# A change to a kernel

A Trainium2 kernel in Tile for eight cores. Each change is traced through the code before it is run; then its result is given, and at the end why.

## The inputs

From the reference program:

~~~python
D_MODEL = 1024
BATCH = 1
SEQ = 2048
DEPTH = 1
CHUNK = 64
D_MIX = D_MODEL
EPS = 1e-5
NEG = -1e30
F_FLOOR = 1e-6
A_DK = 128
A_DV = 128
A_WIDTH = D_MIX // 2
A_HEADS = A_WIDTH // A_DV
A_CHUNK = 16
POOL_WINDOWS = (2, 4, 8, 16)
B_GROUPS = 4
B_WIDTH = D_MIX // 4
B_GDIM = B_WIDTH // B_GROUPS
C_WIDTH = D_MIX - A_WIDTH - B_WIDTH
C_HEAD_DIM = 64
C_Q_HEADS = C_WIDTH // C_HEAD_DIM
C_KV_HEADS = 2
C_KV_WIDTH = C_KV_HEADS * C_HEAD_DIM
WINDOW = 128
N_PREV_CHUNKS = WINDOW // CHUNK - 1
D_IN = 3 * A_WIDTH + B_WIDTH + C_WIDTH + 2 * C_KV_WIDTH + D_MIX
ALPHA = (2.0 * DEPTH) ** 0.25
BETA = (8.0 * DEPTH) ** -0.25
kernel_name = 'hybrid_hgrn2_pool_swa_sink_deepnorm'
_drawn_inputs = setup_float32
def setup_float32(seed: int = 0) -> dict:
    key = jax.random.key(0)
    ks = jax.random.split(key, 12)
    f32 = jnp.float32
    x = jax.random.normal(ks[0], (BATCH, SEQ, D_MODEL), f32)
    w_in = jax.random.normal(ks[1], (DEPTH, D_MODEL, D_IN), f32) * D_MODEL ** -0.5
    b_in = 0.02 * jax.random.normal(ks[2], (DEPTH, D_IN), f32)
    lb_logits = 0.5 * jax.random.normal(ks[3], (DEPTH, A_WIDTH), f32)
    a_norm_gain = 1.0 + 0.05 * jax.random.normal(ks[4], (DEPTH, A_WIDTH), f32)
    pool_w = jax.random.normal(ks[5], (DEPTH, B_GROUPS, B_GDIM, B_GDIM), f32) * B_GDIM ** -0.5
    pool_scale = 1.0 + 0.05 * jax.random.normal(ks[6], (DEPTH, B_WIDTH), f32)
    attn_sinks = 0.5 * jax.random.normal(ks[7], (DEPTH, C_Q_HEADS), f32)
    w_out = jax.random.normal(ks[8], (DEPTH, D_MIX, D_MODEL), f32) * (D_MIX ** -0.5) * BETA
    b_out = 0.02 * jax.random.normal(ks[9], (DEPTH, D_MODEL), f32)
    ln_gain = 1.0 + 0.05 * jax.random.normal(ks[10], (DEPTH, D_MODEL), f32)
    ln_bias = 0.02 * jax.random.normal(ks[11], (DEPTH, D_MODEL), f32)
    return {'x': x, 'w_in': w_in, 'b_in': b_in, 'lb_logits': lb_logits,
            'a_norm_gain': a_norm_gain, 'pool_w': pool_w, 'pool_scale': pool_scale,
            'attn_sinks': attn_sinks, 'w_out': w_out, 'b_out': b_out,
            'ln_gain': ln_gain, 'ln_bias': ln_bias}
def setup_float32(seed=0):
    import zlib
    import numpy as np
    out = dict(_drawn_inputs(seed))
    spreads = {}
    factors = {'b_in': 6.34,
     'a_norm_gain': 5.684,
     'pool_scale': 8.0,
     'attn_sinks': 8.0,
     'b_out': 3.5,
     'ln_bias': 2.835}
    for name, (base, spread) in spreads.items():
        noise = np.random.default_rng([zlib.crc32(name.encode()), seed]).standard_normal(out[name].shape)
        drawn = base * np.exp(spread * noise) if base else spread * noise
        out[name] = __import__('jax').numpy.asarray(drawn.astype(out[name].dtype))
    for name, factor in factors.items():
        out[name] = (out[name] * factor).astype(out[name].dtype)
    return out
def setup_inputs():
    return {k: jnp.asarray(v).astype(jnp.bfloat16) for k, v in setup_float32(0).items()}
~~~

## The kernel

This version passes the check below.

~~~python
from concourse import bass, mybir
from concourse.replica_groups import PhysicalAddress, get_dma_mask_from_physical, logical_to_physical_core_id
DT = mybir.dt
ALU = mybir.AluOpType
ACTF = mybir.ActivationFunctionType
AX = mybir.AxisListType
ET = mybir.EngineType
NCORE = 8
SEQ = 2048
TOK = SEQ // NCORE
HALO = 64
D = 1024
KT = D // 128
EPS = 1e-5
F_FLOOR = 1e-6
NEG = -1e30
ALPHA = 2.0 ** 0.25
OFF_Q, OFF_F, OFF_I, OFF_U, OFF_QC, OFF_KC, OFF_VC, OFF_Z = 0, 512, 1024, 1536, 1792, 2048, 2176, 2304
R_Q, R_F, R_I, R_U, R_KC, R_VC, R_Z, R_GAIN, R_PS, R_QC, NROW = 0, 4, 8, 12, 16, 17, 18, 26, 30, 32, 34
def input_shard_spec():
    return {}
def kernel(tc, ins, outs):
    nc = tc.nc
    bf, f32, i32 = DT.bfloat16, DT.float32, DT.int32
    out = outs[0]
    x = ins["x"][0]
    w_in = ins["w_in"][0].rearrange("(k p) e -> p k e", p=128)
    b_in = ins["b_in"]
    w_out = ins["w_out"][0].rearrange("(k p) e -> p k e", p=128)
    V, S, G, T, Y = nc.vector, nc.scalar, nc.gpsimd, nc.tensor, nc.sync
    pid = nc.partition_id()
    with (
        tc.sbuf_pool(name="c", bufs=1) as cp,
        tc.psum_pool(name="ps", bufs=6) as pp,
        tc.psum_pool(name="lps", bufs=2) as lp,
        tc.manual_schedule(engines={ET.PE, ET.Activation, ET.DVE, ET.Pool, ET.SP}),
    ):
        def bank(shape, dtype=f32):
            return pp.tile(shape, dtype, name="bank")
        def sb(shape, dtype, name):
            return cp.tile(shape, dtype, name=name)
        xn = sb([128, 2, D], bf, "xn")
        w = sb([128, KT, 3328], bf, "w")
        wo = sb([128, KT, D], bf, "wo")
        vrow = sb([NROW, 128], bf, "vrow")
        sinks = sb([128, 2], bf, "sinks")
        pw = sb([128, 2, 128], bf, "pw")
        lng = sb([128, D], bf, "lng")
        xh = lng[0:HALO, :]
        kn = sb([128, 8, 128], bf, "kn")
        lnb = kn[:].rearrange("p a b -> p (a b)")
        yr = sb([128, 2, 2, 512], f32, "yr")
        bout = sb([128, D], bf, "bout")
        LV = (1, 2, 4, 8, 16, 32, 64)
        KQ = sb([128, 16, 1024], bf, "KQ")
        kk, qq = KQ[:, 0, :], KQ[:, 1, :]
        Kl = {1: kk, **{2 * h: KQ[:, 2 + i, :] for i, h in enumerate(LV)}}
        Ql = {h: KQ[:, 9 + i, :] for i, h in enumerate(LV)}
        q128 = sb([128, 1024], bf, "q128")
        Ql[128] = q128[:]
        yall = sb([128, 7, 2, D], bf, "yall")
        fT = sb([128, 2048], f32, "fT")
        Tl, off = {}, 0
        for h in (1, *(2 * h for h in LV)):
            Tl[h] = fT[:, off:off + 1024 // h]
            off += 1024 // h
        def load_w(a, b, q=None, ks=slice(None)):
            return (q or Y).dma_start(out=w[:, ks, a:b], in_=w_in[:, ks, a:b])
        load_w(OFF_F, OFF_F + 256, S, slice(0, 4))
        for tt in range(2):
            Y.dma_start(out=xn[:, tt, :], in_=x[bass.ds(pid * TOK + tt * 128, 128), :])
        load_w(OFF_F, OFF_F + 256, Y, slice(4, 8))
        load_w(OFF_F + 256, OFF_F + 512)
        rows = lambda v: v.rearrange("(a b) -> a b", b=128)
        S.dma_start(out=vrow[0:26, :], in_=rows(b_in[0, :]))
        S.dma_start(out=vrow[R_GAIN:R_GAIN + 4, :], in_=rows(ins["a_norm_gain"][0, :]))
        S.dma_start(out=vrow[R_PS:R_PS + 2, :], in_=rows(ins["pool_scale"][0, :]))
        S.dma_start(
            out=vrow[R_QC:R_QC + 2, :].rearrange("g (k d) -> g k d", k=2),
            in_=b_in[0, OFF_QC:OFF_QC + 256].rearrange("(k g d) -> g k d", k=2, g=2),
        )
        load_w(OFF_I, OFF_I + 256)
        load_w(OFF_I + 256, OFF_I + 512)
        load_w(OFF_Q, OFF_Q + 256)
        Y.dma_start(out=xh, in_=x[bass.ds((pid * TOK + (SEQ - HALO)) % SEQ, HALO), :])
        load_w(OFF_Q + 256, OFF_Q + 512)
        G.memset(pw[:], 0.0)
        for half in range(2):
            r = half * 64
            Y.dma_start(
                out=pw[r:r + 64, :, r:r + 64],
                in_=ins["pool_w"][0].rearrange("(t h) i o -> h i t o", h=2)[half],
            )
        Y.dma_start(out=bout[:], in_=ins["b_out"][0, :].partition_broadcast(128))
        load_w(OFF_KC, OFF_Z)
        for g in range(2):
            for kv in range(2):
                d0, s0 = OFF_QC + g * 128 + kv * 64, OFF_QC + kv * 128 + g * 64
                Y.dma_start(out=w[:, :, d0:d0 + 64], in_=w_in[:, :, s0:s0 + 64])
        for g in range(2):
            Y.dma_start(
                out=sinks[g * 64:(g + 1) * 64, :],
                in_=ins["attn_sinks"][0, :].rearrange("(k g) -> g k", g=2)[g].partition_broadcast(64),
            )
        load_w(OFF_U, OFF_QC)
        SC = sb([128, 2, 4, 128], bf, "SC")
        V.memset(SC[:].bitcast(f32), 0.0)
        ident = sb([128, 128], bf, "ident")
        G.memset(ident[:], 0.0)
        G.affine_select(
            out=ident[:], in_=ident[:], compare_op=ALU.not_equal, fill=1.0, base=0,
            pattern=[[-1, 128]], channel_multiplier=1,
        )
        si = sb([128, 32], i32, "si")
        ti = sb([128, 32], i32, "ti")
        rk = sb([128, 8], f32, "rk")
        tpos = sb([128, 16], f32, "tpos")
        iw = sb([128, 2], f32, "iw")
        G.iota(si[:], pattern=[[0, 32]], base=0, channel_multiplier=1)
        G.iota(ti[:], pattern=[[1, 32]], base=0, channel_multiplier=0)
        G.iota(rk[:], pattern=[[1, 8]], base=0, channel_multiplier=0, allow_small_or_imprecise_dtypes=True)
        G.iota(tpos[:], pattern=[[1, 16]], base=1, channel_multiplier=0, allow_small_or_imprecise_dtypes=True)
        for g, win in enumerate((2, 4, 8, 16)):
            r = (g % 2) * 64
            G.memset(iw[r:r + 64, g // 2:g // 2 + 1], 1.0 / win)
        epst = sb([128, 1], f32, "epst")
        G.memset(epst[:], EPS)
        mhalf = sb([128, 4], f32, "mhalf")
        G.memset(mhalf[:], -0.5)
        warm_act = sb([128, 1], f32, "warm_act")
        S.activation(warm_act[:], epst[:], ACTF.Sigmoid)
        V.tensor_single_scalar(si[:], si[:], 31, op=ALU.bitwise_and)
        xo = sb([128, 32], i32, "xo")
        gt = sb([128, 32], f32, "gt")
        xm = sb([128, 32], f32, "xm")
        V.tensor_tensor(xo[:], si[:], ti[:], op=ALU.bitwise_xor)
        V.tensor_tensor(gt[:], ti[:], si[:], op=ALU.is_gt)
        V.tensor_tensor(xm[:], xo[:], gt[:], op=ALU.mult)
        deq = sb([128, 32], f32, "deq")
        V.tensor_single_scalar(deq[:], xo[:], 0.0, op=ALU.is_equal)
        masks = sb([128, 5, 32], DT.uint8, "masks")
        for j in range(5):
            V.tensor_single_scalar(masks[:, j, :], xm[:], float(2 ** j), op=ALU.is_ge)
        first = sb([128, 1], f32, "first")
        V.tensor_single_scalar(first[:], rk[:, bass.ds(pid, 1)], 0.0, op=ALU.is_equal)
        has_prev = sb([128, 1], f32, "has_prev")
        V.tensor_scalar(has_prev[:], first[:], -1.0, 1.0, op0=ALU.mult, op1=ALU.add)
        negm0 = sb([128, 1], f32, "negm0")
        V.tensor_scalar(negm0[:], first[:], NEG, None, op0=ALU.mult)
        rc = sb([128, 2, 16], f32, "rc")
        for tl in range(2):
            V.tensor_copy(rc[:, tl, :], tpos[:])
        V.reciprocal(rc[:], rc[:])
        riw = sb([128, 2], f32, "riw")
        V.reciprocal(riw[:], iw[:])
        for tl in range(2):
            V.tensor_scalar(rc[:, tl, :], rc[:, tl, :], first[:], iw[:, tl:tl + 1], op0=ALU.mult, op1=ALU.max)
            V.tensor_scalar(rc[:, tl, :], rc[:, tl, :], riw[:, tl:tl + 1], None, op0=ALU.mult)
        warm = bank([128, 512])
        for _ in range(7):
            T.matmul(warm[:], lhsT=SC[:, 0, 0, :], rhs=SC[:, 0, :, :], start=True, stop=True)
        xT = sb([128, KT, HALO + TOK], bf, "xT")
        for tt in range(2):
            c0 = HALO + tt * 128
            for half, copy in ((0, V.tensor_copy), (1, S.copy)):
                pt = bank([128, 4, 128], bf)
                for k in range(4):
                    T.transpose(pt[:, k, :], xn[:, tt, (half * 4 + k) * 128:(half * 4 + k + 1) * 128], ident[:])
                copy(xT[:, half * 4:half * 4 + 4, c0:c0 + 128], pt[:])
        xTm = xT[:, :, HALO:HALO + TOK]
        vb = sb([128, NROW], f32, "vb")
        pt = bank([128, NROW], bf)
        T.transpose(pt[:], vrow[:], ident[0:NROW, 0:NROW])
        V.tensor_copy(vb[:], pt[:])
        nvb = sb([128, 4], f32, "nvb")
        V.tensor_scalar(nvb[:], vb[:, R_F:R_F + 4], -1.0, None, op0=ALU.mult)
        def proj_T(col, dst_ps, rhs=None):
            for k in range(KT):
                T.matmul(dst_ps, lhsT=w[:, k, col:col + 128], rhs=(xTm if rhs is None else rhs)[:, k, :], start=(k == 0), stop=(k == KT - 1))
        def heads(half):
            return lambda v: v.rearrange("p (a t) -> p a t", a=2)[:, half:half + 1, :]
        def tile_of(tt):
            return lambda v: v.rearrange("p (d a t) -> p d a t", d=4, a=2)[:, :, tt, :]
        def blk(v, h, part):
            return part(v).rearrange("p d (b s j) -> p d b s j", s=2, j=h)
        def tot(h, part):
            return part(Tl[h]).rearrange("p d (b s) -> p d b s", s=2)
        def decay_level(dst, src, h, side, part, q=None):
            a, b, t_ = blk(dst, h, part), blk(src, h, part), tot(h, part)[:, :, :, 1 - side:2 - side]
            (q or G).tensor_copy(a[:, :, :, 1 - side, :], b[:, :, :, 1 - side, :])
            o, i = a[:, :, :, side, :], b[:, :, :, side, :]
            V.tensor_tensor(o, i, t_.to_broadcast(list(i.shape)), op=ALU.mult)
        def total_level(h, half):
            part = heads(half)
            V.tensor_tensor(part(Tl[2 * h]), tot(h, part)[:, :, :, 0], tot(h, part)[:, :, :, 1], op=ALU.mult)
        def clamp(half):
            c0, c1 = half * 512, (half + 1) * 512
            V.tensor_scalar(Tl[1][:, c0:c1], Tl[1][:, c0:c1], F_FLOOR, None, op0=ALU.max)
        def decay_level_pool(dst, src, h, side, part):
            a, b, t_ = blk(dst, h, part), blk(src, h, part), tot(h, part)[:, :, :, 1 - side:2 - side]
            G.tensor_copy(a[:, :, :, 1 - side, :], b[:, :, :, 1 - side, :])
            o, i = a[:, :, :, side, :], b[:, :, :, side, :]
            G.tensor_tensor(o, i, t_.to_broadcast(list(i.shape)), op=ALU.mult)
        def k_level(h, half):
            decay_level(Kl[2 * h], Kl[h], h, 0, heads(half))
        for hv in range(2):
            pss = []
            for h in (2 * hv, 2 * hv + 1):
                ps = bank([128, TOK])
                proj_T(OFF_F + h * 128, ps[:])
                S.activation(Tl[1][:, h * TOK:(h + 1) * TOK], ps[:], ACTF.Sigmoid, bias=vb[:, R_F + h:R_F + h + 1])
                pss.append(ps)
            for h in (2 * hv, 2 * hv + 1):
                S.activation(kk[:, h * TOK:(h + 1) * TOK], pss[h % 2][:], ACTF.Sigmoid, bias=nvb[:, h:h + 1], scale=-1.0)
        clamp(0)
        total_level(1, 0)
        total_level(2, 0)
        k_level(1, 0)
        clamp(1)
        k_level(2, 0)
        for i, h in enumerate(LV):
            if 4 * h <= 64:
                total_level(4 * h, 0)
            total_level(h, 1)
            if 4 * h <= 64:
                k_level(4 * h, 0)
            k_level(h, 1)
        F128 = sb([128, 8], f32, "F128")
        V.tensor_copy(F128[:], Tl[128])
        F2 = F128[:].rearrange("p (h t) -> p h t", t=2)
        k128 = Kl[128]
        va = sb([128, 2, 512], bf, "va")
        for tt in range(2):
            ps = bank([128, 512])
            for j in range(4):
                T.matmul(
                    ps[:, j * 128:(j + 1) * 128], lhsT=ident[0:NROW, R_I + j:R_I + j + 1].to_broadcast([NROW, 128]), rhs=vrow[:],
                    start=(j == 0), stop=False,
                )
            for k in range(KT):
                T.matmul(ps[:], lhsT=xT[:, k, HALO + tt * 128:HALO + (tt + 1) * 128], rhs=w[:, k, OFF_I:OFF_I + 512], start=False, stop=(k == KT - 1))
            S.copy(va[:, tt, :], ps[:])
        def residual_scale(tt):
            S.activation(yr[:, tt].rearrange("p a b -> p (a b)"), xn[:, tt, :], ACTF.Copy, scale=ALPHA)
        def residual_bias(tt):
            yt = yr[:, tt].rearrange("p a b -> p (a b)")
            G.tensor_tensor(yt, yt, bout[:], op=ALU.add)
        residual_scale(0)
        residual_bias(0)
        S.activation(warm_act[:], epst[:], ACTF.Silu)
        groups = [list(range(8))]
        XW = 64 + 2
        mine = sb([128, 8, XW], bf, "mine")
        every = sb([128, 8, XW], bf, "every")
        Sx = sb([128, 8, 64], f32, "Sx")
        sx = sb([128, 8, 64], bf, "sx")
        S0 = sb([128, 8, 64], bf, "S0")
        V.memset(Sx[:, 0, :], 0.0)
        def q_proj(tt):
            ps = bank([128, 4, 128])
            for h in range(4):
                proj_T(OFF_Q + h * 128, ps[:, h, :], rhs=xTm[:, :, tt * 128:(tt + 1) * 128])
            return ps
        def q_silu(tt, ps):
            for h in range(4):
                S.activation(tile_of(tt)(qq)[:, h, :], ps[:, h, :], ACTF.Silu, bias=vb[:, R_Q + h:R_Q + h + 1])
        def q_first(tt):
            part = tile_of(tt)
            V.tensor_tensor(part(Ql[1]), part(qq), part(Tl[1]), op=ALU.mult)
        def q_level(h, tt, q=None):
            decay_level(Ql[2 * h], Ql[h], h, 1, tile_of(tt), q)
        npw = sb([128, 2, 128], bf, "npw")
        pws = sb([128, 2, 128], bf, "pws")
        V.tensor_scalar(npw[:], pw[:], -1.0, None, op0=ALU.mult)
        for tl in range(2):
            V.tensor_scalar(pws[:, tl, :], pw[:, tl, :], iw[:, tl:tl + 1], None, op0=ALU.mult)
        qps = q_proj(0)
        for half, copy in ((0, S.copy), (1, V.tensor_copy)):
            pt = bank([128, 4, 128], bf)
            for i in range(4):
                T.transpose(pt[:, i, :], k128[:, (half * 4 + i) * 128:(half * 4 + i + 1) * 128], ident[:])
            copy(kn[:, half * 4:half * 4 + 4, :], pt[:])
        pt = bank([128, KT, HALO], bf)
        for k in range(KT):
            T.transpose(pt[:, k, :], xh[:, k * 128:(k + 1) * 128], ident[0:HALO, 0:HALO])
        S.activation(xT[:, :, 0:HALO], pt[:], ACTF.Copy, scale=has_prev[:])
        q_silu(0, qps)
        V.tensor_tensor(
            mine[:, :, 64:66].bitcast(f32).rearrange("p (h a) o -> p h (a o)", a=2),
            F2[:, :, 0:1].to_broadcast([128, 4, 2]), F2[:, :, 1:2].to_broadcast([128, 4, 2]), op=ALU.mult,
        )
        Ups = []
        for tt in range(2):
            ps = bank([128, 4, 128])
            for hd in range(4):
                T.matmul(ps[:, hd, :], lhsT=kn[:, hd * 2 + tt, :], rhs=va[:, tt, hd * 128:(hd + 1) * 128], start=True, stop=True)
            Ups.append(ps)
        U0 = sb([128, 4, 128], f32, "U0")
        S.copy(U0[:], Ups[0][:])
        for hd in range(4):
            summed = V.scalar_tensor_tensor(
                mine[:, 2 * hd:2 * hd + 2, 0:64], U0[:, hd, :].rearrange("p (a v) -> p a v", a=2), F2[:, hd, 1:2],
                Ups[1][:, hd, :].rearrange("p (a v) -> p a v", a=2), op0=ALU.mult, op1=ALU.add,
            )
        cx = tc.collective(replica_groups=groups, shared_outs=[every[:], S0[:]], sems=2)
        cc = cx.__enter__()
        inc = cc.remote_dma_broadcast_einops(every[:], mine[:], remote_sem=cc.sems[0], rearrange="R p S f -> S p R f")
        cc.wait_inc(cc.sems[0], inc, acquire=[every[:]])
        def scan(r):
            V.scalar_tensor_tensor(
                Sx[:, r + 1, :], Sx[:, r, :], every[:, r, 64:66].bitcast(f32), every[:, r, 0:64], op0=ALU.mult, op1=ALU.add
            )
        q_first(0)
        q_level(1, 0)
        q_level(2, 0)
        q_level(4, 0)
        q_level(8, 0)
        V.tensor_copy(Sx[:, 1, :], every[:, 0, 0:64])
        q_level(16, 0)
        scan(1)
        scan(2)
        q_level(32, 0)
        scan(3)
        scan(4)
        q_level(64, 0)
        scan(5)
        scan(6)
        scanned = V.tensor_copy(sx[:], Sx[:])
        inc = cc.remote_dma_broadcast_einops(S0[:], sx[:], remote_sem=cc.sems[1], rearrange="R p S f -> S p R f")
        cc.wait_inc(cc.sems[1], inc, acquire=[S0[:]])
        cx.__exit__(None, None, None)
        yend = tc.collective(replica_groups=groups, shared_outs=[yall[:]], sems=6)
        yc = yend.__enter__()
        def hold(dma, behind):
            tc.add_manual_dep(
                dma.ins, behind.ins.name, mybir.DependencyInfo(mybir.DependencyClass.Sync, mybir.DependencyReason.DATA),
                reason="the state exchanges go ahead of later weights",
            )
        hold(load_w(OFF_Z, OFF_Z + 256), summed)
        load_w(OFF_Z + 256, OFF_Z + 512)
        hold(load_w(OFF_Z + 512, OFF_Z + 768), scanned)
        load_w(OFF_Z + 768, OFF_Z + 1024)
        for k in (0, 2, 4, 6):
            Y.dma_start(out=wo[:, k:k + 2, :], in_=w_out[:, k:k + 2, :])
        kcT = sb([128, HALO + TOK], bf, "kcT")
        ps = bank([128, HALO + TOK])
        proj_T(OFF_KC, ps[:], rhs=xT)
        S.activation(kcT[:], ps[:], ACTF.Identity, bias=vb[:, R_KC:R_KC + 1])
        q_silu(1, q_proj(1))
        PSL = {}
        def level(hh, tt):
            if hh in (0, 8):
                PSL["bank"] = lp.tile([128, 4, 4, 32], f32, name="lbank")
            i = (0, 1, 2, 4).index(hh) if hh < 8 else (8, 16).index(hh)
            ps = PSL["bank"]
            ql = qq if hh == 0 else Ql[hh]
            kl = kk if hh == 0 else Kl[hh]
            for hd in range(4):
                for g in range(4):
                    o = hd * 256 + tt * 128 + g * 32
                    T.matmul(ps[g * 32:(g + 1) * 32, i, hd, :], lhsT=kl[:, o:o + 32], rhs=ql[:, o:o + 32], start=True, stop=True, tile_position=(0, g * 32))
            PSL[hh, tt] = ps[:, i, :, :]
        sc = sb([128, 2, 4, 32], bf, "sc")
        def merge(hh, tt):
            if hh == 0:
                V.tensor_tensor(sc[:, tt], PSL[0, tt], deq[:].unsqueeze(1).to_broadcast([128, 4, 32]), op=ALU.mult)
            else:
                V.copy_predicated(sc[:, tt], masks[:, LV.index(hh), :].unsqueeze(1).to_broadcast([128, 4, 32]), PSL[hh, tt])
        def big_levels(tt):
            ps = bank([128, 512])
            ps32 = ps[:, 0:128].rearrange("p (h t) -> p h t", h=4)
            ps64 = ps[0:64, 128:384].rearrange("p (h t) -> p h t", h=4)
            for hd in range(4):
                for b in range(2):
                    o = hd * 256 + tt * 128 + b * 64
                    T.matmul(ps32[b * 64:b * 64 + 32, hd, :], lhsT=Kl[32][:, o:o + 32], rhs=Ql[32][:, o + 32:o + 64], start=True, stop=True, tile_position=(0, b * 64))
            for hd in range(4):
                o = hd * 256 + tt * 128
                T.matmul(ps64[:, hd, :], lhsT=Kl[64][:, o:o + 64], rhs=Ql[64][:, o + 64:o + 128], start=True, stop=True)
            return ps32, ps64
        def fill_big(tt, ps32, ps64):
            for b in range(2):
                S.copy(SC[b * 64:b * 64 + 32, tt, :, b * 64 + 32:b * 64 + 64], ps32[b * 64:b * 64 + 32, :, :])
            S.copy(SC[0:64, tt, :, 64:128], ps64[:])
        def fill(tt):
            for g in range(4):
                V.tensor_copy(SC[g * 32:(g + 1) * 32, tt, :, g * 32:(g + 1) * 32], sc[g * 32:(g + 1) * 32, tt])
        qcT = sb([128, 4, 2, 64], bf, "qcT")
        for g in range(2):
            ps = bank([128, TOK])
            proj_T(OFF_QC + g * 128, ps[:])
            S.activation(qcT[:, :, g, :], ps[:].rearrange("p (c t) -> p c t", c=4), ACTF.Identity, bias=vb[:, R_QC + g:R_QC + g + 1])
        warm_exp = sb([128, 1], f32, "warm_exp")
        S.activation(warm_exp[:], epst[:], ACTF.Exp)
        sps = []
        for kv in range(2):
            ps = bank([128, 4, 128])
            for c in range(4):
                T.matmul(
                    ps[:, c, :],
                    lhsT=qcT[kv * 64:(kv + 1) * 64, c, :, :],
                    rhs=kcT[kv * 64:(kv + 1) * 64, c * 64:c * 64 + 128],
                    start=True, stop=True,
                )
            sps.append(ps)
        level(0, 0)
        level(1, 0)
        level(2, 0)
        level(4, 0)
        level(8, 0)
        level(16, 0)
        big = big_levels(0)
        fill_big(0, *big)
        W = 16 + TOK
        uT = sb([128, 2, W], f32, "uT")
        ub = sb([128, 2, TOK], bf, "ub")
        def u_proj(tl):
            ps = bank([128, W])
            proj_T(OFF_U + tl * 128, ps[:], rhs=xT[:, :, HALO - 16:HALO + TOK])
            S.copy(uT[:, tl, :], ps[:])
            S.copy(ub[:, tl, :], ps[:, 16:W])
        u_proj(0)
        u_proj(1)
        mx = sb([128, 2, 4], f32, "mx")
        ngm = sb([128, 2, 4], f32, "ngm")
        sink32 = sb([128, 2], f32, "sink32")
        sink8 = sink32[:].unsqueeze(2).to_broadcast([128, 2, 4])
        den = sb([128, 2, 4], f32, "den")
        esk = sb([128, 2, 4], f32, "esk")
        p = sb([128, 2, 4, 128], bf, "p")
        def exps(kv):
            for c in range(4):
                S.activation(p[:, kv, c, :], sps[kv][:, c, :], ACTF.Exp, bias=ngm[:, kv, c:c + 1], scale=0.125, accum_out=den[:, kv, c:c + 1])
        V.tensor_copy(sink32[:], sinks[:])
        for kv in range(2):
            V.tensor_scalar(sps[kv][:, 0, 0:64], sps[kv][:, 0, 0:64], negm0[:], None, op0=ALU.add)
        V.tensor_reduce(mx[:, 0, :], sps[0][:], axis=AX.X, op=ALU.max)
        V.tensor_reduce(mx[:, 1, :], sps[1][:], axis=AX.X, op=ALU.max)
        V.scalar_tensor_tensor(mx[:], mx[:], 0.125, sink8, op0=ALU.mult, op1=ALU.max)
        merge(0, 0)
        V.tensor_scalar(ngm[:], mx[:], -1.0, None, op0=ALU.mult)
        merge(1, 0)
        V.tensor_tensor(esk[:], sink8, mx[:], op=ALU.subtract)
        for h in (2, 4, 8, 16):
            merge(h, 0)
        fill(0)
        exps(0)
        exps(1)
        S.activation(esk[:], esk[:], ACTF.Exp)
        vcT = sb([128, HALO + TOK], bf, "vcT")
        ps = bank([128, HALO + TOK])
        proj_T(OFF_VC, ps[:], rhs=xT)
        V.tensor_scalar(vcT[:], ps[:], vb[:, R_VC:R_VC + 1], None, op0=ALU.add)
        q_first(1)
        for h in (1, 2, 4):
            q_level(h, 1, V)
        sA = yr[:, 1].rearrange("p a b -> p (a b)")[:, 0:2 * W].rearrange("p (a b) -> p a b", a=2)
        sB = sb([128, 2, W], f32, "sB")
        G.tensor_tensor(sA[:, :, 2:W], uT[:, :, 2:W], uT[:, :, 1:W - 1], op=ALU.add)
        Y.dma_start(out=lng[:], in_=ins["ln_gain"][0, :].partition_broadcast(128))
        Y.dma_start(out=lnb, in_=ins["ln_bias"][0, :].partition_broadcast(128))
        G.tensor_tensor(sB[:, :, 4:W], sA[:, :, 4:W], sA[:, :, 2:W - 2], op=ALU.add)
        G.tensor_tensor(sA[:, 1, 8:W], sB[:, 1, 8:W], sB[:, 1, 4:W - 4], op=ALU.add)
        G.tensor_tensor(sB[64:128, 1, 16:W], sA[64:128, 1, 16:W], sA[64:128, 1, 8:W - 8], op=ALU.add)
        zg = sb([128, 8, TOK], bf, "zg")
        mixT = sb([128, 8, TOK], bf, "mixT")
        def z_proj(tt, es):
            ps = bank([128, len(es), 128])
            for i, e in enumerate(es):
                proj_T(OFF_Z + e * 128, ps[:, i, :], rhs=xTm[:, :, tt * 128:(tt + 1) * 128])
            return ps
        def z_silu(tt, es, ps):
            for i, e in enumerate(es):
                S.activation(zg[:, e, tt * 128:(tt + 1) * 128], ps[:, i, :], ACTF.Silu, bias=vb[:, R_Z + e:R_Z + e + 1])
        S0h = S0[:].rearrange("p (h a) v -> p h (a v)", a=2)
        S1 = sb([128, 4, 128], bf, "S1")
        ysend = sb([128, 2, D], bf, "ysend")
        ss = sb([128, 2, 4], f32, "ss")
        on = sb([128, 2, 4, 128], bf, "on")
        junk = sb([128, 2, 128], bf, "junk")
        pos = []
        def a_out(tt):
            po = bank([128, 4, 128])
            for hd in range(4):
                th = hd * 2 + tt
                T.matmul(po[:, hd, :], lhsT=SC[:, tt, hd, :], rhs=va[:, tt, hd * 128:(hd + 1) * 128], start=True, stop=False)
                T.matmul(po[:, hd, :], lhsT=q128[:, th * 128:(th + 1) * 128], rhs=(S0h if tt == 0 else S1)[:, hd, :], start=False, stop=True)
            pos.append(po)
        def a_squares(tt):
            for hd in range(4):
                S.activation(junk[:, hd % 2, :], pos[tt][:, hd, :], ACTF.Square, scale=128.0 ** -0.5, accum_out=ss[:, tt, hd:hd + 1])
        def a_on(tt):
            V.tensor_tensor(on[:, tt], pos[tt][:], ss[:, tt, :].unsqueeze(2).to_broadcast([128, 4, 128]), op=ALU.mult)
        def mixed(src, e, tt):
            c0, c1 = tt * 128, (tt + 1) * 128
            V.scalar_tensor_tensor(
                mixT[:, e, c0:c1], src, vb[:, R_GAIN + e:R_GAIN + e + 1], zg[:, e, c0:c1], op0=ALU.mult, op1=ALU.mult
            )
        def a_mix(tt):
            pt = bank([128, 4, 128], bf)
            for hd in range(4):
                T.transpose(pt[:, hd, :], on[:, tt, hd, :], ident[:])
            for hd in range(4):
                mixed(pt[:, hd, :], hd, tt)
        lo, hi = (0, 1, 2, 3), (4, 5, 6, 7)
        V.tensor_tensor(den[:], den[:], esk[:], op=ALU.add)
        V.reciprocal(den[:], den[:])
        a_out(0)
        a_squares(0)
        z_lo = z_proj(0, lo)
        G.tensor_scalar(ss[:, 0, :], ss[:, 0, :], EPS, None, op0=ALU.add)
        G.tensor_tensor(ss[:, 0, :], ss[:, 0, :], mhalf[:], op=ALU.pow)
        for h in (8, 16, 32, 64):
            decay_level_pool(Ql[2 * h], Ql[h], h, 1, tile_of(1))
        z_silu(0, lo, z_lo)
        def p_norm(tt):
            cs = slice(2 * tt, 2 * tt + 2)
            V.tensor_tensor(p[:, :, cs], p[:, :, cs], den[:, :, cs].unsqueeze(3).to_broadcast([128, 2, 2, 128]), op=ALU.mult)
        p_norm(0)
        vc = sb([128, 4, 128], bf, "vc")
        pt = bank([128, 4, 128], bf)
        for c in range(4):
            T.transpose(pt[:, c, :], vcT[:, c * 64:c * 64 + 128], ident[:])
        V.tensor_copy(vc[:], pt[:])
        z_silu(0, hi, z_proj(0, hi))
        sw = sb([128, 2, TOK], bf, "sw")
        for src, pr in ((sA, slice(0, 64)), (sB, slice(64, 128))):
            V.tensor_tensor(src[pr, :, 16:32], src[pr, :, 16:32], rc[pr], op=ALU.mult)
        for src, pr in ((sA, slice(0, 64)), (sB, slice(64, 128))):
            V.tensor_copy(sw[pr], src[pr, :, 16:W])
        a_on(0)
        pT = sb([128, 2, 4, 128], bf, "pT")
        def p_transpose(tt):
            cs = slice(2 * tt, 2 * tt + 2)
            pt = bank([128, 2, 2, 128], bf)
            for kv in range(2):
                for c in range(2):
                    T.transpose(pt[:, kv, c, :], p[:, kv, 2 * tt + c, :], ident[:])
            V.tensor_copy(pT[:, :, cs], pt[:])
        def pool_attn(tt):
            ps = bank([128, 4, 128])
            ts = slice(tt * 128, tt * 128 + 128)
            for tl in range(2):
                T.matmul(ps[:, tl, :], lhsT=pws[:, tl, :], rhs=sw[:, tl, ts], start=True, stop=False)
                T.matmul(ps[:, tl, :], lhsT=npw[:, tl, :], rhs=ub[:, tl, ts], start=False, stop=True)
            for kv in range(2):
                for c in range(2):
                    for g in range(2):
                        T.matmul(
                            ps[g * 64:(g + 1) * 64, 2 + kv, c * 64:(c + 1) * 64],
                            lhsT=vc[:, 2 * tt + c, kv * 64:(kv + 1) * 64],
                            rhs=pT[:, kv, 2 * tt + c, g * 64:(g + 1) * 64],
                            start=True, stop=True, tile_position=(0, g * 64),
                        )
            return ps
        def pool_attn_mix(tt, ps):
            ts = slice(tt * 128, tt * 128 + 128)
            for tl in range(2):
                mixed(ps[:, tl, :], 4 + tl, tt)
            V.tensor_tensor(mixT[:, 6:8, ts], ps[:, 2:4, :], zg[:, 6:8, ts], op=ALU.mult)
        p_transpose(0)
        level(0, 1)
        level(1, 1)
        a_mix(0)
        level(2, 1)
        level(4, 1)
        pool_attn_mix(0, pool_attn(0))
        residual_scale(1)
        residual_bias(1)
        for hd in range(4):
            V.scalar_tensor_tensor(S1[:, hd, :], S0h[:, hd, :], F2[:, hd, 0:1], U0[:, hd, :], op0=ALU.mult, op1=ALU.add)
        p_norm(1)
        p_transpose(1)
        st = sb([128, 3, 6], f32, "st")
        mv = sb([128, 2, 2], f32, "mv")
        rstd = sb([128, 2, 2], f32, "rstd")
        ysum = sb([128, 2], f32, "ysum")
        nmean = sb([128, 1], f32, "nmean")
        yt = [yr[:, tt].rearrange("p a b -> p (a b)") for tt in range(2)]
        def out_mm(tt, a, b):
            ps = bank([128, b - a])
            for e in range(8):
                T.matmul(ps[:], lhsT=mixT[:, e, tt * 128:(tt + 1) * 128], rhs=wo[:, e, a:b], start=(e == 0), stop=(e == 7))
            return ps
        def norm(tt, parts, act):
            rs, nm = rstd[:, tt, 0:1], rstd[:, tt, 1:2]
            V.scalar_tensor_tensor(nm, mv[:, tt, 0:1], -1.0, rs, op0=ALU.mult, op1=ALU.mult)
            for i, (a, b) in enumerate(parts):
                if i < act:
                    S.activation(ysend[:, tt, a:b], yt[tt][:, a:b], ACTF.Identity, bias=nm, scale=rs)
                else:
                    V.tensor_scalar(ysend[:, tt, a:b], yt[tt][:, a:b], mv[:, tt, 0:1], rs, op0=ALU.subtract, op1=ALU.mult)
            for a, b in parts[act:] + parts[:act]:
                yn = ysend[:, tt, a:b]
                V.tensor_tensor(yn, yn, lng[:, a:b], op=ALU.mult)
                V.tensor_tensor(yn, yn, lnb[:, a:b], op=ALU.add)
        merge(0, 1)
        merge(1, 1)
        merge(2, 1)
        merge(4, 1)
        o0 = out_mm(0, 0, 512)
        V.scalar_tensor_tensor(yt[0][:, 0:512], o0[:], 1.0, yt[0][:, 0:512], op0=ALU.mult, op1=ALU.add, accum_out=ysum[:, 0:1])
        level(8, 1)
        level(16, 1)
        big = big_levels(1)
        fill_big(1, *big)
        merge(8, 1)
        merge(16, 1)
        fill(1)
        o1 = out_mm(0, 512, 1024)
        V.scalar_tensor_tensor(yt[0][:, 512:1024], o1[:], 1.0, yt[0][:, 512:1024], op0=ALU.mult, op1=ALU.add, accum_out=ysum[:, 1:2])
        V.tensor_tensor(mv[:, 0, 0:1], ysum[:, 0:1], ysum[:, 1:2], op=ALU.add)
        V.tensor_scalar(nmean[:], mv[:, 0, 0:1], -1.0 / D, None, op0=ALU.mult)
        V.tensor_scalar(mv[:, 0, 0:1], mv[:, 0, 0:1], 1.0 / D, None, op0=ALU.mult)
        a_out(1)
        a_squares(1)
        poc = pool_attn(1)
        S.activation(ysend[:, 0, :], yt[0], ACTF.Square, bias=nmean[:], accum_out=mv[:, 0, 1:2])
        G.tensor_scalar(ss[:, 1, :], ss[:, 1, :], EPS, None, op0=ALU.add)
        G.tensor_tensor(ss[:, 1, :], ss[:, 1, :], mhalf[:], op=ALU.pow)
        G.tensor_scalar(rstd[:, 0, 0:1], mv[:, 0, 1:2], 1.0 / D, EPS, op0=ALU.mult, op1=ALU.add)
        G.tensor_tensor(rstd[:, 0, 0:1], rstd[:, 0, 0:1], mhalf[:, 0:1], op=ALU.pow)
        z_silu(1, lo, z_proj(1, lo))
        a_on(1)
        norm(0, [(0, 512), (512, 1024)], 1)
        z_silu(1, hi, z_proj(1, hi))
        S.activation(rstd[:, 1, 0:1], epst[:], ACTF.Sqrt)
        a_mix(1)
        pool_attn_mix(1, poc)
        for i, (a, b) in enumerate(((0, 512), (512, 768), (768, 1024))):
            o_ = out_mm(1, a, b)
            V.tensor_tensor(yt[1][:, a:b], o_[:], yt[1][:, a:b], op=ALU.add)
            V.bn_stats(st[:, i, :], yt[1][:, a:b])
        V.bn_aggr(mv[:, 1, :], st[:])
        S.activation(rstd[:, 1, 0:1], mv[:, 1, 1:2], ACTF.Sqrt, bias=epst[:])
        V.reciprocal(rstd[:, 1, 0:1], rstd[:, 1, 0:1])
        norm(1, [(256, 512), (512, 768), (768, 1024), (0, 256)], 3)
        ov = out[0].rearrange("(r t p) d -> p r t d", p=128, t=2)
        for tt in range(2):
            Y.dma_start(out=ov[:, 0, tt, :], in_=ysend[:, tt, :])
        pieces = [(0, slice(h * 512, h * 512 + 512)) for h in range(2)] + [(1, slice(h * 256, h * 256 + 256)) for h in range(4)]
        for arm in tc.SwitchCoreId([ET.Pool]):
            rank = arm.logical % 8
            me = int(arm) % 128
            dst = logical_to_physical_core_id(arm.logical - rank, arm.node_id_4)
            if rank == 0:
                yc.wait_entry_barrier(synchronizes=[yall[:]])
                total = sum(
                    bin(get_dma_mask_from_physical(logical_to_physical_core_id(arm.logical + r, arm.node_id_4), me)).count("1")
                    for r in range(1, NCORE)
                )
                for i, (tt, cols) in enumerate(pieces):
                    yc.wait_inc(yc.sems[i], total, acquire=[yall[:, :, tt, cols]])
                    G.dma_start(out=ov[:, 1:8, tt, cols], in_=yall[:, :, tt, cols])
            else:
                pa = PhysicalAddress.from_phys(dst, node_id=arm.node_id_4)
                for i, (tt, cols) in enumerate(pieces):
                    yc.remote_dma(
                        yall[:, rank - 1, tt, cols], ysend[:, tt, cols], remote_sem=yc.sems[i], pid=pa.pnc, routing_id=pa.rid,
                        dma_engine_mask=get_dma_mask_from_physical(me, dst),
                    )
        yend.__exit__(None, None, None)
~~~

## The check

Each version is built for the chip and then run in the instruction-level simulator with its race detector on. The run must end, and the outputs must be finite and agree with the reference within bounds. A version can fail by a data race, a semaphore race, a deadlock, NaN or inf, wrong values, a read of memory that it has not written, or a refusal by the build. The simulator fills memory that was never written with NaN and refuses most reads of bytes that still belong to an earlier tile. Tile gives a tile its slot at its first write; tiles of one tag take their slots in the order in which the code first writes them, while other ready work may be reordered; a deadlock over slots is found when the kernel is built.

## Change 1, to the kernel above

~~~diff
--- before.py
+++ after.py
@@ -240,6 +240,8 @@
             for k in range(KT):
                 T.matmul(ps[:], lhsT=xT[:, k, HALO + tt * 128:HALO + (tt + 1) * 128], rhs=w[:, k, OFF_I:OFF_I + 512], start=False, stop=(k == KT - 1))
             S.copy(va[:, tt, :], ps[:])
+            if tt == 0:
+                S.activation(warm_act[:], epst[:], ACTF.Silu)
         def residual_scale(tt):
             S.activation(yr[:, tt].rearrange("p a b -> p (a b)"), xn[:, tt, :], ACTF.Copy, scale=ALPHA)
         def residual_bias(tt):
@@ -247,7 +249,6 @@
             G.tensor_tensor(yt, yt, bout[:], op=ALU.add)
         residual_scale(0)
         residual_bias(0)
-        S.activation(warm_act[:], epst[:], ACTF.Silu)
         groups = [list(range(8))]
         XW = 64 + 2
         mine = sb([128, 8, XW], bf, "mine")
@@ -284,7 +285,6 @@
         for k in range(KT):
             T.transpose(pt[:, k, :], xh[:, k * 128:(k + 1) * 128], ident[0:HALO, 0:HALO])
         S.activation(xT[:, :, 0:HALO], pt[:], ACTF.Copy, scale=has_prev[:])
-        q_silu(0, qps)
         V.tensor_tensor(
             mine[:, :, 64:66].bitcast(f32).rearrange("p (h a) o -> p h (a o)", a=2),
             F2[:, :, 0:1].to_broadcast([128, 4, 2]), F2[:, :, 1:2].to_broadcast([128, 4, 2]), op=ALU.mult,
@@ -297,6 +297,7 @@
             Ups.append(ps)
         U0 = sb([128, 4, 128], f32, "U0")
         S.copy(U0[:], Ups[0][:])
+        q_silu(0, qps)
         for hd in range(4):
             summed = V.scalar_tensor_tensor(
                 mine[:, 2 * hd:2 * hd + 2, 0:64], U0[:, hd, :].rearrange("p (a v) -> p a v", a=2), F2[:, hd, 1:2],
@@ -385,32 +386,6 @@
         def fill(tt):
             for g in range(4):
                 V.tensor_copy(SC[g * 32:(g + 1) * 32, tt, :, g * 32:(g + 1) * 32], sc[g * 32:(g + 1) * 32, tt])
-        qcT = sb([128, 4, 2, 64], bf, "qcT")
-        for g in range(2):
-            ps = bank([128, TOK])
-            proj_T(OFF_QC + g * 128, ps[:])
-            S.activation(qcT[:, :, g, :], ps[:].rearrange("p (c t) -> p c t", c=4), ACTF.Identity, bias=vb[:, R_QC + g:R_QC + g + 1])
-        warm_exp = sb([128, 1], f32, "warm_exp")
-        S.activation(warm_exp[:], epst[:], ACTF.Exp)
-        sps = []
-        for kv in range(2):
-            ps = bank([128, 4, 128])
-            for c in range(4):
-                T.matmul(
-                    ps[:, c, :],
-                    lhsT=qcT[kv * 64:(kv + 1) * 64, c, :, :],
-                    rhs=kcT[kv * 64:(kv + 1) * 64, c * 64:c * 64 + 128],
-                    start=True, stop=True,
-                )
-            sps.append(ps)
-        level(0, 0)
-        level(1, 0)
-        level(2, 0)
-        level(4, 0)
-        level(8, 0)
-        level(16, 0)
-        big = big_levels(0)
-        fill_big(0, *big)
         W = 16 + TOK
         uT = sb([128, 2, W], f32, "uT")
         ub = sb([128, 2, TOK], bf, "ub")
@@ -421,47 +396,74 @@
             S.copy(ub[:, tl, :], ps[:, 16:W])
         u_proj(0)
         u_proj(1)
+        warm_exp = sb([128, 1], f32, "warm_exp")
+        S.activation(warm_exp[:], epst[:], ACTF.Exp)
+        level(0, 0)
+        level(1, 0)
+        level(2, 0)
+        level(4, 0)
+        level(8, 0)
+        level(16, 0)
+        big = big_levels(0)
+        fill_big(0, *big)
+        qcT = sb([128, 4, 2, 64], bf, "qcT")
+        for g in range(2):
+            ps = bank([128, TOK])
+            proj_T(OFF_QC + g * 128, ps[:])
+            S.activation(qcT[:, :, g, :], ps[:].rearrange("p (c t) -> p c t", c=4), ACTF.Identity, bias=vb[:, R_QC + g:R_QC + g + 1])
+        sps = {}
+        def scores(tt):
+            ps = bank([128, 2, 2, 128])
+            for kv in range(2):
+                for i in range(2):
+                    c = 2 * tt + i
+                    T.matmul(
+                        ps[:, kv, i, :],
+                        lhsT=qcT[kv * 64:(kv + 1) * 64, c, :, :],
+                        rhs=kcT[kv * 64:(kv + 1) * 64, c * 64:c * 64 + 128],
+                        start=True, stop=True,
+                    )
+            sps[tt] = ps
         mx = sb([128, 2, 4], f32, "mx")
         ngm = sb([128, 2, 4], f32, "ngm")
         sink32 = sb([128, 2], f32, "sink32")
-        sink8 = sink32[:].unsqueeze(2).to_broadcast([128, 2, 4])
+        sink4 = sink32[:].unsqueeze(2).to_broadcast([128, 2, 2])
         den = sb([128, 2, 4], f32, "den")
         esk = sb([128, 2, 4], f32, "esk")
         p = sb([128, 2, 4, 128], bf, "p")
-        def exps(kv):
-            for c in range(4):
-                S.activation(p[:, kv, c, :], sps[kv][:, c, :], ACTF.Exp, bias=ngm[:, kv, c:c + 1], scale=0.125, accum_out=den[:, kv, c:c + 1])
+        def maxima(tt):
+            ps, cs = sps[tt], slice(2 * tt, 2 * tt + 2)
+            if tt == 0:
+                V.tensor_scalar(ps[:, :, 0, 0:64], ps[:, :, 0, 0:64], negm0[:], None, op0=ALU.add)
+            V.tensor_reduce(mx[:, :, cs], ps[:], axis=AX.X, op=ALU.max)
+            V.scalar_tensor_tensor(mx[:, :, cs], mx[:, :, cs], 0.125, sink4, op0=ALU.mult, op1=ALU.max)
+            V.tensor_scalar(ngm[:, :, cs], mx[:, :, cs], -1.0, None, op0=ALU.mult)
+            V.tensor_tensor(esk[:, :, cs], sink4, mx[:, :, cs], op=ALU.subtract)
+        def exps(tt):
+            for kv in range(2):
+                for i in range(2):
+                    c = 2 * tt + i
+                    S.activation(p[:, kv, c, :], sps[tt][:, kv, i, :], ACTF.Exp, bias=ngm[:, kv, c:c + 1], scale=0.125, accum_out=den[:, kv, c:c + 1])
+            cs = slice(2 * tt, 2 * tt + 2)
+            S.activation(esk[:, :, cs], esk[:, :, cs], ACTF.Exp)
+        def p_norm(tt):
+            cs = slice(2 * tt, 2 * tt + 2)
+            V.tensor_tensor(den[:, :, cs], den[:, :, cs], esk[:, :, cs], op=ALU.add)
+            V.reciprocal(den[:, :, cs], den[:, :, cs])
+            V.tensor_tensor(p[:, :, cs], p[:, :, cs], den[:, :, cs].unsqueeze(3).to_broadcast([128, 2, 2, 128]), op=ALU.mult)
         V.tensor_copy(sink32[:], sinks[:])
-        for kv in range(2):
-            V.tensor_scalar(sps[kv][:, 0, 0:64], sps[kv][:, 0, 0:64], negm0[:], None, op0=ALU.add)
-        V.tensor_reduce(mx[:, 0, :], sps[0][:], axis=AX.X, op=ALU.max)
-        V.tensor_reduce(mx[:, 1, :], sps[1][:], axis=AX.X, op=ALU.max)
-        V.scalar_tensor_tensor(mx[:], mx[:], 0.125, sink8, op0=ALU.mult, op1=ALU.max)
-        merge(0, 0)
-        V.tensor_scalar(ngm[:], mx[:], -1.0, None, op0=ALU.mult)
-        merge(1, 0)
-        V.tensor_tensor(esk[:], sink8, mx[:], op=ALU.subtract)
-        for h in (2, 4, 8, 16):
+        for h in (0, 1, 2, 4, 8, 16):
             merge(h, 0)
         fill(0)
-        exps(0)
-        exps(1)
-        S.activation(esk[:], esk[:], ACTF.Exp)
+        scores(0)
+        maxima(0)
         vcT = sb([128, HALO + TOK], bf, "vcT")
-        ps = bank([128, HALO + TOK])
-        proj_T(OFF_VC, ps[:], rhs=xT)
-        V.tensor_scalar(vcT[:], ps[:], vb[:, R_VC:R_VC + 1], None, op0=ALU.add)
-        q_first(1)
-        for h in (1, 2, 4):
-            q_level(h, 1, V)
         sA = yr[:, 1].rearrange("p a b -> p (a b)")[:, 0:2 * W].rearrange("p (a b) -> p a b", a=2)
         sB = sb([128, 2, W], f32, "sB")
         G.tensor_tensor(sA[:, :, 2:W], uT[:, :, 2:W], uT[:, :, 1:W - 1], op=ALU.add)
         Y.dma_start(out=lng[:], in_=ins["ln_gain"][0, :].partition_broadcast(128))
         Y.dma_start(out=lnb, in_=ins["ln_bias"][0, :].partition_broadcast(128))
         G.tensor_tensor(sB[:, :, 4:W], sA[:, :, 4:W], sA[:, :, 2:W - 2], op=ALU.add)
-        G.tensor_tensor(sA[:, 1, 8:W], sB[:, 1, 8:W], sB[:, 1, 4:W - 4], op=ALU.add)
-        G.tensor_tensor(sB[64:128, 1, 16:W], sA[64:128, 1, 16:W], sA[64:128, 1, 8:W - 8], op=ALU.add)
         zg = sb([128, 8, TOK], bf, "zg")
         mixT = sb([128, 8, TOK], bf, "mixT")
         def z_proj(tt, es):
@@ -503,32 +505,29 @@
             for hd in range(4):
                 mixed(pt[:, hd, :], hd, tt)
         lo, hi = (0, 1, 2, 3), (4, 5, 6, 7)
-        V.tensor_tensor(den[:], den[:], esk[:], op=ALU.add)
-        V.reciprocal(den[:], den[:])
         a_out(0)
         a_squares(0)
-        z_lo = z_proj(0, lo)
+        exps(0)
+        q_first(1)
+        q_level(1, 1, V)
         G.tensor_scalar(ss[:, 0, :], ss[:, 0, :], EPS, None, op0=ALU.add)
         G.tensor_tensor(ss[:, 0, :], ss[:, 0, :], mhalf[:], op=ALU.pow)
-        for h in (8, 16, 32, 64):
+        G.tensor_tensor(sA[:, 1, 8:W], sB[:, 1, 8:W], sB[:, 1, 4:W - 4], op=ALU.add)
+        G.tensor_tensor(sB[64:128, 1, 16:W], sA[64:128, 1, 16:W], sA[64:128, 1, 8:W - 8], op=ALU.add)
+        for h in (2, 4, 8, 16, 32, 64):
             decay_level_pool(Ql[2 * h], Ql[h], h, 1, tile_of(1))
-        z_silu(0, lo, z_lo)
-        def p_norm(tt):
-            cs = slice(2 * tt, 2 * tt + 2)
-            V.tensor_tensor(p[:, :, cs], p[:, :, cs], den[:, :, cs].unsqueeze(3).to_broadcast([128, 2, 2, 128]), op=ALU.mult)
+        ps = bank([128, HALO + TOK])
+        proj_T(OFF_VC, ps[:], rhs=xT)
+        S.activation(vcT[:], ps[:], ACTF.Identity, bias=vb[:, R_VC:R_VC + 1])
+        z_silu(0, lo, z_proj(0, lo))
+        a_on(0)
         p_norm(0)
         vc = sb([128, 4, 128], bf, "vc")
         pt = bank([128, 4, 128], bf)
         for c in range(4):
             T.transpose(pt[:, c, :], vcT[:, c * 64:c * 64 + 128], ident[:])
         V.tensor_copy(vc[:], pt[:])
-        z_silu(0, hi, z_proj(0, hi))
         sw = sb([128, 2, TOK], bf, "sw")
-        for src, pr in ((sA, slice(0, 64)), (sB, slice(64, 128))):
-            V.tensor_tensor(src[pr, :, 16:32], src[pr, :, 16:32], rc[pr], op=ALU.mult)
-        for src, pr in ((sA, slice(0, 64)), (sB, slice(64, 128))):
-            V.tensor_copy(sw[pr], src[pr, :, 16:W])
-        a_on(0)
         pT = sb([128, 2, 4, 128], bf, "pT")
         def p_transpose(tt):
             cs = slice(2 * tt, 2 * tt + 2)
@@ -558,19 +557,25 @@
             for tl in range(2):
                 mixed(ps[:, tl, :], 4 + tl, tt)
             V.tensor_tensor(mixT[:, 6:8, ts], ps[:, 2:4, :], zg[:, 6:8, ts], op=ALU.mult)
+        a_mix(0)
         p_transpose(0)
+        for src, pr in ((sA, slice(0, 64)), (sB, slice(64, 128))):
+            V.tensor_tensor(src[pr, :, 16:32], src[pr, :, 16:32], rc[pr], op=ALU.mult)
+        for src, pr in ((sA, slice(0, 64)), (sB, slice(64, 128))):
+            V.tensor_copy(sw[pr], src[pr, :, 16:W])
+        z_silu(0, hi, z_proj(0, hi))
+        pool_attn_mix(0, pool_attn(0))
         level(0, 1)
         level(1, 1)
-        a_mix(0)
         level(2, 1)
         level(4, 1)
-        pool_attn_mix(0, pool_attn(0))
+        scores(1)
         residual_scale(1)
-        residual_bias(1)
         for hd in range(4):
             V.scalar_tensor_tensor(S1[:, hd, :], S0h[:, hd, :], F2[:, hd, 0:1], U0[:, hd, :], op0=ALU.mult, op1=ALU.add)
-        p_norm(1)
-        p_transpose(1)
+        residual_bias(1)
+        maxima(1)
+        exps(1)
         st = sb([128, 3, 6], f32, "st")
         mv = sb([128, 2, 2], f32, "mv")
         rstd = sb([128, 2, 2], f32, "rstd")
@@ -614,6 +619,8 @@
         V.tensor_scalar(mv[:, 0, 0:1], mv[:, 0, 0:1], 1.0 / D, None, op0=ALU.mult)
         a_out(1)
         a_squares(1)
+        p_norm(1)
+        p_transpose(1)
         poc = pool_attn(1)
         S.activation(ysend[:, 0, :], yt[0], ACTF.Square, bias=nmean[:], accum_out=mv[:, 0, 1:2])
         G.tensor_scalar(ss[:, 1, :], ss[:, 1, :], EPS, None, op0=ALU.add)
~~~

### Trace

1. Hunks in order.
 - The Silu warm-up on `warm_act` moves between the two `va` copies.
 - `q_silu(0, qps)` moves behind `S.copy(U0...)`, so one "bank" slot lives longer.
 - Query projection, scores and levels are reordered behind `u_proj`. `sps` becomes per token tile, `[128, 2, 2, 128]`.
 - `maxima`, `exps` and `p_norm` work on `cs = slice(2*tt, 2*tt+2)` of `mx`, `ngm`, `den`, `esk`, `p`.
 - `vcT` is now written by ScalarE, and levels 2 and 4 of query tile 1 go to GpSimd.
 - The last two window sums, the `sw` copies, `a_mix(0)`, `z_silu(0, hi)` and `pool_attn(0)` change place.
 - `scores(1)`, `maxima(1)` and `exps(1)` come late. `p_norm(1)` and `p_transpose(1)` follow `a_out(1)`.

2. Warm-up. `S.activation(warm_act[:], epst[:], ACTF.Silu)` reads `epst`, set by a memset long before. `warm_act` has no reader. Nothing numerical depends on it.

3. Does holding `qps` exhaust the six slots? First writes run `qps`, two `k128` transpose tiles, the halo tile, `Ups[0]`, `Ups[1]`: exactly six. The next is the `kcT` projection, a seventh. It needs one release. The two `k128` tiles are freed by `S.copy` and `V.tensor_copy` into `kn`, and both readers precede anything that waits on the seventh tile. ScalarE's order is kn copy, halo activation, U0 copy, `q_silu`; each needs only PE work already among the six. The older `va` tiles are freed by ScalarE copies ahead of all this. No cycle forms.

4. Does anyone read `qq` before the moved `q_silu(0)`? The first reader is `q_first(0)`, after the collective's broadcast in the text, and `q_silu` still precedes it. `summed` is still bound to the last VectorE instruction, so `hold(..., summed)` keeps its meaning. The broadcast needs `mine`, which needs `Ups` and `F2` and not `qq`.

5. Bank order from there: kc, q1, u0, u1, big0, qc0, qc1, scores0, po0, vc, z_lo, the vc transpose, a_mix, p_transpose, z_hi, pool, scores1, o0, big1, o1, po1, p_transpose1, poc, z lo, z hi, a_mix1, outputs. ScalarE frees kc, q1, u0, u1, big0, qc0, qc1 in that same order. `fill_big(0)` now sits before the qc activations and waits on `Ql[32]`, `Ql[64]`, which VectorE and GpSimd make among the scans. Those wait for the exchange, not for qc or scores. qc1 is the seventh tile and can take kc's slot. This stretch progresses.

6. Middle stretch. VectorE runs merges, `fill(0)`, `maxima(0)`, `q_first(1)`, `q_level(1, 1, V)`, `a_on(0)`, `p_norm(0)`, vc copy, the four `mixed`, pT copy, the `rc` and `sw` work, `pool_attn_mix(0)`. PE runs scores0, `a_out(0)`, vc, z_lo, vc transposes, a_mix transposes, p transposes, z_hi, `pool_attn(0)`. scores0 is freed by `exps(0)`, which ScalarE reaches after `a_squares(0)`; that needs po0, which needs `SC` and `S0`. po0 is freed by `a_on(0)`, which needs `ss` raised to a power on GpSimd, issued before the long decay work. The a_mix transposes need `on`; the p transposes need `p_norm(0)`; both are earlier on VectorE than consumers of later PE tiles. z_hi is consumed by ScalarE after z_lo. Every wait points backward.

7. Late stretch. scores1 is held until `exps(1)`. ScalarE has `residual_scale(1)` before it, which waits for the `sw` copy that reads `sA`. `maxima(1)` precedes the merges on VectorE, and `exps(1)` precedes `fill_big(1)` on ScalarE. After `a_out(1)` PE writes the p transposes, needing `p_norm(1)`; VectorE reaches it after the o1 sums, whose PE work is earlier. po1, p_transpose1, poc, z lo, z hi and a_mix1 make six, with p_transpose1 freed before poc's operands are ready. The output tile takes a freed slot.

8. The two-slot `lbank`. Levels 0, 1, 2, 4 of tile 0 use the first tile, 8 and 16 the second. `level(0, 1)` needs `merge(0..4, 0)` done, and all six merges precede `fill(0)`. `level(8, 1)` needs merges 8 and 16 of tile 0, also done by then.

9. Do the re-sliced scores keep the indices? In `scores(0)`, i = 0, 1 are chunks 0, 1; in `scores(1)`, chunks 2, 3. The old mask hit chunk 0, keys 0:64 for each kv; the new `ps[:, :, 0, 0:64]` under `tt == 0` hits the same. `mx[:, :, cs]` and the reduction of `[128,2,2,128]` agree at `[128,2,2]`, as does `sink4`. The tile is 4 x 128 x 4 = 2048 bytes, one bank. Each matmul has its own columns and does not accumulate, so the Trainium skill's PSUM warning about a later first matmul clearing bits costs nothing: only bits are cleared, not data.

10. `den`: each `p_norm(tt)` adds `esk` and inverts only its two columns, once each. `accum_out` writes columns c = 0..3 for both kv, two per call. The old whole-tensor add and reciprocal are removed, so nothing is inverted twice.

11. Operand legality of GpSimd levels 2 and 4: `Ql`, `Tl` are in SBUF, and for h = 2 the view is 128 x 4 x 32 x 2, the same rank as h = 8. Level 2 reads `Ql[2]` from VectorE, a tracked dependency. Consecutive GpSimd levels stay in their own partitions, so the Trainium skill's warning about one core reading another core's partitions is not met. `vcT` on ScalarE reads PSUM and writes bf16 SBUF, with a per-partition bias: legal and the same value.

12. `sA` aliases `yr[:, 1]`. Its sums finish on GpSimd, `rc` multiplies and `sw` copies read it, then `residual_scale(1)` overwrites. That text order is kept, all through one tile, so Tile orders it. `uT` is read only by the early sum. The `lng` and `lnb` DMAs come after the last reads of `xh` and `kn`.

13. Names: `p_norm` is defined before `p_norm(0)`; `vc`, `sw`, `pT` exist before `pool_attn(0)`; no use of `sink8` or `z_lo` remains. `S1` is written before `a_out(1)`.

14. Weighing: no fault stands. The riskiest access is `pool_attn(0)` reading `sw`, filled later than before from the aliased `sA`; `V.tensor_copy(sw[pr], src[pr, :, 16:W])` precedes both it and `residual_scale(1)`. The slot order holds as well. The forecast is a pass.

Verdict before the run: it passes the check (chance of passing: 90 in 100).

### Result

The version failed with a data race.

~~~text
concourse.bass_interp.WorkerRaceCondition: Worker process crashed during simulation: 1 (exit code 1), 2 (exit code 1), 3 (exit code 1), 4 (exit code 1), 5 (exit code 1), 6 (exit code 1), 7 (exit code 1), 8 (exit code 1)
Worker 1 raised bass_rust.PsumBankConflict: PSUM bank conflict (core 0): PE WRITE(bank_724) and the earlier PE WRITE(bank_724) both use PSUM bank 3, partitions 0-31, and nothing orders them: the earlier instruction is PE instruction #636 and engine PE is only synchronized with PE instructions through #632. PSUM collision: two Tensor Engine matmuls from different row tiles (stationary operands at SBUF partitions 0 and 64, tiling mode 64x128) write the same PSUM bank quadrant (partitions 0-127 and 0-127) without ordering. The PE array runs different row tiles of one tiling mode concurrently; on  [cut]
Prior Instruction I-726 :  PE Matmult out=[dt.float32@bank_724_set+128:[[512, 128], [1, 128]]] in=[dt.bfloat16@kcT_497_set+64:[[320, 64], [1, 128]], dt.bfloat16@qcT_686_set+128:[[512, 64], [1, 128]]] start_tensor_calc=True stop_tensor_calc=True tile_size=(64, 128) tile_position=(0, 0) ldweights=False  layer=timed_kernel
Current Instruction I-727 :  PE Matmult out=[dt.float32@bank_724_set+256:[[512, 128], [1, 128]]] in=[dt.bfloat16@kcT_497_set+20480:[[320, 64], [1, 128]], dt.bfloat16@qcT_686_set+32768:[[512, 64], [1, 128]]] start_tensor_calc=True stop_tensor_calc=True tile_size=(64, 128) tile_position=(64, 0) ldweights=False  layer=timed_kernel
Prior Instruction Traceback:
File "kernel.py", line 458, in kernel
scores(0)
File "kernel.py", line 420, in scores
T.matmul(
Fil
~~~

## Trying a fix

The message, cut after "concurrently; on", reports two TensorE writes to bank_724. I-726 writes from +128: kv 0, chunk 1, operands from partition 0. I-727 writes from +256: kv 1, chunk 0, operands from partition 64 (kcT offset 20480 = 64 x 320). `scores(tt)` sets this off with its single `ps = bank([128, 2, 2, 128])` for both kv. Disjoint columns do not help: both writes cover the same bank quadrants, and PE was synchronized only through #632 while I-726 is #636. The Trainium skill's PSUM page says different row tiles need separation. `scores(1)` repeats the slip. The repair needs one bank per kv, as before the change, while keeping scores per token tile. Readers `maxima` and `exps` must follow; splitting there preserves the new order and needs no extra wait.

~~~diff
--- before.py
+++ after.py
@@ -414,15 +414,15 @@
         sps = {}
         def scores(tt):
-            ps = bank([128, 2, 2, 128])
             for kv in range(2):
+                ps = bank([128, 2, 128])
                 for i in range(2):
                     c = 2 * tt + i
                     T.matmul(
-                        ps[:, kv, i, :],
+                        ps[:, i, :],
                         lhsT=qcT[kv * 64:(kv + 1) * 64, c, :, :],
                         rhs=kcT[kv * 64:(kv + 1) * 64, c * 64:c * 64 + 128],
                         start=True, stop=True,
                     )
-            sps[tt] = ps
+                sps[tt, kv] = ps
         mx = sb([128, 2, 4], f32, "mx")
         ngm = sb([128, 2, 4], f32, "ngm")
@@ -433,8 +433,10 @@
         p = sb([128, 2, 4, 128], bf, "p")
         def maxima(tt):
-            ps, cs = sps[tt], slice(2 * tt, 2 * tt + 2)
-            if tt == 0:
-                V.tensor_scalar(ps[:, :, 0, 0:64], ps[:, :, 0, 0:64], negm0[:], None, op0=ALU.add)
-            V.tensor_reduce(mx[:, :, cs], ps[:], axis=AX.X, op=ALU.max)
+            cs = slice(2 * tt, 2 * tt + 2)
+            for kv in range(2):
+                ps = sps[tt, kv]
+                if tt == 0:
+                    V.tensor_scalar(ps[:, 0, 0:64], ps[:, 0, 0:64], negm0[:], None, op0=ALU.add)
+                V.tensor_reduce(mx[:, kv, cs], ps[:], axis=AX.X, op=ALU.max)
             V.scalar_tensor_tensor(mx[:, :, cs], mx[:, :, cs], 0.125, sink4, op0=ALU.mult, op1=ALU.max)
             V.tensor_scalar(ngm[:, :, cs], mx[:, :, cs], -1.0, None, op0=ALU.mult)
@@ -444,5 +446,5 @@
                 for i in range(2):
                     c = 2 * tt + i
-                    S.activation(p[:, kv, c, :], sps[tt][:, kv, i, :], ACTF.Exp, bias=ngm[:, kv, c:c + 1], scale=0.125, accum_out=den[:, kv, c:c + 1])
+                    S.activation(p[:, kv, c, :], sps[tt, kv][:, i, :], ACTF.Exp, bias=ngm[:, kv, c:c + 1], scale=0.125, accum_out=den[:, kv, c:c + 1])
             cs = slice(2 * tt, 2 * tt + 2)
             S.activation(esk[:, :, cs], esk[:, :, cs], ACTF.Exp)
~~~

Each score bank now receives matmuls from one row tile only, for both token tiles. The new risk is one more live slot per `scores` call among six. Even if each tile waits for the sixth before it, `a_mix(0)` and `p_transpose(0)` wait for `exps(0)`, and `p_transpose(1)` and `poc` wait for `exps(1)`. Both need only earlier PE work, so no cycle forms. Indices and the mask stay equal; a second hidden race remains the smaller doubt. Chance of passing: 88 in 100.

The patched version passed the check.

The pass confirms that one bank per kv removes the reported conflict and that the two extra score tiles fit the six slots; the patched version was not run on a chip. The patch cures the fault without ordering the matmuls of one kv against those of the other. It gives up the single score tile of each `scores` call, so `maxima` reduces once per kv, and `maxima(0)` also masks once per kv. Both calls of `scores` are mended by the same lines.

## Why change 1 failed

The deciding rule comes from the message and the PSUM page: different row tiles may not access one bank at once, and software must order them. Queue order alone does not supply that order. Within one kv both matmuls use the same row tile, so they may share a bank.

Before the change `ps = bank([128, 4, 128])` stood inside `for kv in range(2)`, so each kv wrote its own bank and no order between them was needed.

A chip would be harmed: the page gives error 1004 for this pairing at four or more fp32 columns, and these matmuls write 128.

The trace in hindsight. Step 9 went wrong. It computed "2048 bytes, one bank" and closed with "Each matmul has its own columns and does not accumulate". That answers only the clearing of bits. It never asked from which SBUF partitions each matmul reads.

The printed `lhsT=qcT[kv * 64:(kv + 1) * 64, c, :, :]` with destination `ps[:, kv, i, :]` showed two row tiles entering one bank. The removed allocation inside the kv loop was the warning.

Step 5 holds: its list has every "bank" tile from kc onward, with one slot for scores0 in the failing version; the patched version needs two. Step 14 carried the fault of step 9 on: "no fault stands" is false, and it ranked `sw` as the riskiest access instead of the score tile.

To carry over. When a change regroups matmuls that contract over partial partition ranges into one PSUM tile, compare the operands' start partitions for every pair of writes in that bank. Different row tiles of one tiling mode may not write the same PSUM bank quadrant without an ordering, even with disjoint columns.
